# A change to a kernel

A Trainium2 kernel in Tile for eight cores. Each change is traced through the code before it is run; then its result is given, and at the end why.

## The inputs

From the reference program:

~~~python
D_MODEL = 2048
BATCH = 1
SEQ = 256
DEPTH = 1
CHUNK = 64
N_META = 16
META_PAD = (-N_META) % CHUNK
D_HG = D_MODEL // 2
HG_HEADS = 8
HG_DK = D_HG // HG_HEADS
D_S5 = D_MODEL - D_HG
S5_GROUP = 16
S5_GROUPS = D_S5 // S5_GROUP
S5_STATE = 64
D_IN = 4 * D_HG + D_S5
D_FF = 5632
CONV_W = 3
EPS = 1e-6
F_FLOOR = 1e-6
DT_MIN = 1e-3
DT_MAX = 1e-1
kernel_name = "hymba_hgrn2_s5_convffn_block"
_first_inputs = setup_float32
_narrow_inputs = setup_float32
~~~

The reference program's inputs, by name, type and shape, before any split over the cores:

~~~text
x: bfloat16 [1, 256, 2048]
meta_tokens: bfloat16 [16, 2048]
lb_logits: bfloat16 [1, 1024]
norm_mix: bfloat16 [1, 2048]
w_in: bfloat16 [1, 2048, 5120]
hg_norm: bfloat16 [1, 1024]
s5_lambda_re: bfloat16 [1, 64, 64]
s5_lambda_im: bfloat16 [1, 64, 64]
s5_log_step: bfloat16 [1, 64]
s5_b_re: bfloat16 [1, 64, 64, 16]
s5_b_im: bfloat16 [1, 64, 64, 16]
s5_c_re: bfloat16 [1, 64, 16, 64]
s5_c_im: bfloat16 [1, 64, 16, 64]
s5_d: bfloat16 [1, 1024]
w_glu: bfloat16 [1, 1024, 1024]
b_glu: bfloat16 [1, 1024]
s5_norm: bfloat16 [1, 1024]
w_out: bfloat16 [1, 2048, 2048]
norm_ffn: bfloat16 [1, 2048]
w_ffn_gate: bfloat16 [1, 2048, 5632]
w_ffn_up: bfloat16 [1, 2048, 5632]
ffn_conv_w: bfloat16 [1, 3, 5632]
ffn_conv_b: bfloat16 [1, 5632]
w_ffn_down: bfloat16 [1, 5632, 2048]
final_norm: bfloat16 [2048]
~~~

## The kernel

This version passes the check below. Parts that the changes do not touch are left out, as marked.

~~~python
import math
from contextlib import ExitStack
import numpy as np
import ml_dtypes
from concourse import mybir, bass
BF = mybir.dt.bfloat16
F32 = mybir.dt.float32
ALU = mybir.AluOpType
ACT = mybir.ActivationFunctionType
AX = mybir.AxisListType
ET = mybir.EngineType
SH = ("core_a", "core_b", "hbm")
EPS = 1e-6
NT = 272
NF = 258
T0F = 14
LV = (4, 8, 16, 32, 64)
CLIP = 40.0
LMAX = float(np.float32(-math.log(1e-6)))
TWO_PI = 6.2831850
MAGIC = 12582912.0
GELU_C = math.sqrt(2.0 / math.pi)
EXPLN = "natural_log_exp_and_others"
# ... lines 24 to 46 left out
def _consts():
    p = np.arange(128)[:, None]
    t = np.arange(128)[None, :]
    W = []
    M = []
# ... lines 52 to 66 left out
    cf = np.zeros((128, 93), np.float32)
# ... lines 68 to 75 left out
def kernel(tc, ins, outs):
    nc = tc.nc
    V, S, G, T = nc.vector, nc.scalar, nc.gpsimd, nc.tensor
    D = nc.sync
    RG = [list(range(8))]
    es = ExitStack()
    def tt(eng, o, a, b, op):
        return eng.tensor_tensor(out=o, in0=a, in1=b, op=op)
    with es:
        sb = es.enter_context(tc.sbuf_pool(name="sb", bufs=1))
        psp = es.enter_context(tc.psum_pool(name="psp", bufs=8))
        def stp(shape, dt, name):
            return sb.tile(shape, dt, name=name)
        def pst(name, shape=(128, 512), dt=F32):
            return psp.tile(list(shape), dt, name=name, tag="ps")
# ... lines 91 to 108 left out
        cf = stp([128, 93], F32, "cft")
# ... lines 110 to 113 left out
        wout = stp([128, 16, 256], BF, "wout")
        wg = stp([128, 16, 704], BF, "wg")
        wu = stp([128, 16, 704], BF, "wu")
        identf = stp([128, 128], F32, "identf")
# ... lines 118 to 120 left out
        ident = cb1[:, 0:128]
# ... lines 122 to 125 left out
        def st(shape, dt, name):
            return cur[0].tile(shape, dt, name=name)
        win = st([128, 16, 5, 128], BF, "win")
# ... lines 129 to 133 left out
        def xchg(dst, src, a2a=False):
            sem = sems.pop(0)
            kw = dict(rearrange="R p S f -> S p R f") if a2a else dict(repeat="R p f -> S p R f")
            cc.remote_dma_broadcast_einops(dst, src, remote_sem=sem, **kw)
            cc.wait_inc(sem, 16, acquire=[dst])
        big = []
        def hold(i, dep):
            tc.add_manual_dep(i.ins, dep.ins.name,
                              mybir.DependencyInfo(mybir.DependencyClass.Sync, mybir.DependencyReason.DATA),
                              reason="queue order")
        def wload(out, in_):
            i = D.dma_start(out=out, in_=in_)
            big.append(i)
            if len(big) > 3:
                hold(i, big[-4])
            return i
        R_LS, R_NM, R_LR, R_LI = 0, 4, 20, 24
        R_CW, R_CWT, R_CB, R_CBT, R_NF, R_HG, R_BG, R_SN = 0, 15, 18, 23, 24, 26, 27, 28
        VE, VL = 32, 32
# ... lines 153 to 156 left out
        cn = {nm: st([128, 64], BF, "cn" + nm) for nm in ("re", "im")}
# ... lines 158 to 162 left out
        bq = st([128, 2, 4, 4, 32], BF, "bq")
        upad = st([128, 4, NT], BF, "upad")
        gk = st([128, 2, 5, 4, 32], BF, "gk")
        SMM = st([128, NF], BF, "SMM")
        ssq = st([128, 3], F32, "ssq")
        ssm = st([128, 1], F32, "ssm")
        xT = st([128, 16, NT], BF, "xT")
# ... lines 170 to 172 left out
        S.dma_start(out=cb1[:], in_=cb1_d[:, :])
        S.dma_start(out=x0[:], in_=ins["x"][0, 0:128, :])
        S.dma_start(out=x1[:], in_=ins["x"][0, 128:256, :])
# ... lines 176 to 178 left out
        G.dma_start(out=vpe[R_NM:R_NM + 16, :], in_=ins["norm_mix"][0].rearrange("(k p) -> k p", p=128))
        G.dma_start(out=xm[:], in_=ins["meta_tokens"][:, :].rearrange("r (b f) -> (r b) f", b=8))
        G.dma_start(out=cf[:], in_=cf_d[:, :])
        for nm in ("re", "im"):
            G.dma_start(out=cn[nm][:], in_=ins["s5_c_" + nm][0].rearrange("g h s -> (g h) s"))
        for nm in ("re", "im"):
# ... lines 185 to 187 left out
        G.tensor_copy(out=identf[:], in_=ident)
        dcb = st([128, 1], BF, "dcb")
        G.dma_start(out=dcb[:], in_=ins["s5_d"][0].rearrange("(p o) -> p o", o=1))
        wv = ins["w_in"][0].rearrange("(k p) (t c) -> p k t c", p=128, t=5)
        def load_in(j):
            wload(win[:, :, j, :], wv[:, :, j, bass.ds(pid * 128, 128)])
        load_in(4)
        load_in(1)
        load_in(0)
        wload(cb2[:], cb2_d[:, :])
        load_in(2)
        load_in(3)
        D.dma_start(out=vpl[R_BG:R_BG + 1, :], in_=ins["b_glu"][:, :])
        D.dma_start(out=vpl[R_SN:R_SN + 1, :], in_=ins["s5_norm"][:, :])
        D.dma_start(out=vpl[R_HG:R_HG + 1, :], in_=ins["hg_norm"][:, :])
        D.dma_start(out=vpl[R_NF:R_NF + 2, :], in_=ins["norm_ffn"][0].rearrange("(m p) -> m p", p=128))
        wload(wglu[:], ins["w_glu"][0].rearrange("(k p) c -> p k c", p=128))
        for j in range(3):
            D.dma_start(out=vpl[R_CW + 5 * j:R_CW + 5 * j + 5, :],
                        in_=ins["ffn_conv_w"][0, j, 0:640].rearrange("(m p) -> m p", p=128))
        D.dma_start(out=vpl[R_CWT:R_CWT + 3, 0:64], in_=ins["ffn_conv_w"][0, :, 640:704])
        D.dma_start(out=vpl[R_CB:R_CB + 5, :], in_=ins["ffn_conv_b"][0, 0:640].rearrange("(m p) -> m p", p=128))
        D.dma_start(out=vpl[R_CBT:R_CBT + 1, 0:64], in_=ins["ffn_conv_b"][:, 640:704])
        V.memset(kk[:], 0.0)
        V.memset(upad[:], 0.0)
        V.memset(bq[:], 0.0)
        V.memset(gk[:], 0.0)
        V.memset(SMM[:], 0.0)
        V.memset(ssq[:, 0:1], 1.0)
        V.tensor_copy(out=vpe[0:4, :].rearrange("p (g s) -> p g s", g=2),
                      in_=lsr[:].unsqueeze(2).to_broadcast([4, 2, 64]))
        def xtr(k0, src):
            tp = pst("tp", (128, 4, 256), BF)
            for j in range(4):
                T.transpose(tp[:, j, 0:128], src[:, (k0 + j) * 128:(k0 + j + 1) * 128], ident)
            return tp
        def evac_v(k0, tp, c0):
            tt(V, xT[:, k0:k0 + 4, c0:c0 + 128], tp[:, :, 0:128],
               vc(R_NM + k0, 4).unsqueeze(2).to_broadcast([128, 4, 128]), ALU.mult)
        def evac_s(k0, tp, c0):
            for j in range(4):
                S.activation(xT[:, k0 + j, c0:c0 + 128], tp[:, j, 0:128], ACT.Copy, scale=vc(R_NM + k0 + j))
        def f3(a):
            return a.rearrange("p a b -> p (a b)")
        S.activation(junk, x0[:], ACT.Square, accum_out=ssq[:, 1:2])
        tx0 = [xtr(k0, x0) for k0 in (0, 4)]
# ... lines 234 to 237 left out
        V.tensor_copy(out=vt[:], in_=vps[:, 0:VE])
        def vc(r, n=1):
            return vt[:, r:r + n]
        sp_n = [0]
        def t4(n=4):
            sp_n[0] += 1
            return st([128, n], F32, f"sp{sp_n[0]}")
        are, dt_, mm, ang = t4(), t4(), t4(), t4()
        aim = vc(R_LI, 4)
        S.activation(dt_[:], vc(R_LS, 4), ACT.Exp)
        V.tensor_scalar(are[:], vc(R_LR, 4), -1e-4, None, op0=ALU.min)
        tt(V, mm[:], are[:], dt_[:], ALU.mult)
        mk5 = st([128, 4, 5], F32, "mk5")
        tt(V, mk5[:], mm[:].unsqueeze(2).to_broadcast([128, 4, 5]),
           cf[:, 1:6].unsqueeze(1).to_broadcast([128, 4, 5]), ALU.mult)
        th = t4()
        S.activation(th[:], mm[:], ACT.Tanh, scale=0.5)
        S.activation(f3(mk5[:]), f3(mk5[:]), ACT.Exp)
        S.preload_act_table(ACT.Sin)
        tt(V, ang[:], aim, dt_[:], ALU.mult)
        y1, yr = t4(), t4()
        V.tensor_scalar(y1[:], ang[:], 1.0 / (2 * math.pi), None, op0=ALU.mult)
        V.tensor_scalar(yr[:], y1[:], MAGIC, MAGIC, op0=ALU.add, op1=ALU.subtract)
        tt(V, y1[:], y1[:], yr[:], ALU.subtract)
        def turns_a(eng, Y, n0, n):
            tt(eng, Y[:, 0], y1[:].unsqueeze(2).to_broadcast([128, 4, n]),
               cf[:, n0:n0 + n].unsqueeze(1).to_broadcast([128, 4, n]), ALU.mult)
            eng.tensor_scalar(Y[:, 1], Y[:, 0], 0.25, None, op0=ALU.add)
        def turns_b(eng, Y, Yk):
            eng.tensor_scalar(Yk[:], Y[:], MAGIC, MAGIC, op0=ALU.add, op1=ALU.subtract)
            tt(eng, Y[:], Y[:], Yk[:], ALU.subtract)
        def turns_c(Y):
            f4 = Y[:].rearrange("p a b c -> p (a b c)")
            S.activation(f4, f4, ACT.Sin, scale=TWO_PI)
        Ys, Yks = st([128, 2, 4, 6], F32, "Ys"), st([128, 2, 4, 6], F32, "Yks")
        Yb, Ykb = st([128, 2, 4, 68], F32, "Yb"), st([128, 2, 4, 68], F32, "Ykb")
        turns_a(V, Ys, 0, 6)
        turns_b(V, Ys, Yks)
        turns_c(Ys)
        sn, cs = Ys[:, 0], Ys[:, 1]
        turns_a(G, Yb, 6, 68)
        turns_b(G, Yb, Ykb)
        S.activation(junk, x1[:], ACT.Square, accum_out=ssq[:, 2:3])
        S.activation(junk[:, 0:256], xm[:], ACT.Square, accum_out=ssm[:])
        evac_v(0, tx0[0], 16)
        evac_v(4, tx0[1], 16)
        tpm = pst("tpm", (128, 2, 512), BF)
        for m in range(2):
            T.transpose(tpm[:, m, 0:128], xm[:, m * 128:(m + 1) * 128], ident)
        for m in range(2):
            tt(V, xT[:, :, 0:16].rearrange("p (b m) t -> p m b t", m=2)[:, m],
               tpm[:, m, 0:128].rearrange("p (t b) -> p b t", b=8),
               vc(R_NM, 16).rearrange("p (b m) -> p m b", m=2)[:, m].unsqueeze(2).to_broadcast([128, 8, 16]), ALU.mult)
        evac_v(8, tx0[2], 16)
        cw = st([128, 2, 2, 64], BF, "cw")
        for i, nm in enumerate(("re", "im")):
            for h in range(2):
                V.tensor_scalar(cw[:, i, h, :], cn[nm][:], cf[:, 74 + h:75 + h], None, op0=ALU.mult)
        mps = pst("mps")
        ups = pst("ups")
        tx1 = [xtr(k0, x1) for k0 in (0, 4, 8, 12)]
        T.matmul(mps[0:16, 0:1], lhsT=cf[:, 77:93], rhs=ssm[:], start=True, stop=True)
        evac_s(12, tx0[3], 16)
        Ybb = st([128, 2, 4, 68], BF, "Ybb")
        S.activation(Ybb[:].rearrange("p a b c -> p (a b c)"), Yb[:].rearrange("p a b c -> p (a b c)"), ACT.Sin, scale=TWO_PI)
        snT, csT = Ybb[:, 0], Ybb[:, 1]
        evac_s(8, tx1[2], 144)
        evac_s(12, tx1[3], 144)
        S.preload_act_table_set(EXPLN)
        Ar = st([128, 4, 5], F32, "Ar")
        Ai = st([128, 4, 5], F32, "Ai")
        nAr = st([128, 4, 5], F32, "nAr")
        nAi = st([128, 4, 5], F32, "nAi")
        mag = mk5[:, :, 1]
        xre, s2, den, t1_, t2_, zr, zi = t4(), t4(), t4(), t4(), t4(), t4(), t4()
        tt(V, Ar[:], mk5[:], cs[:, :, 1:6], ALU.mult)
        tt(V, Ai[:], mk5[:], sn[:, :, 1:6], ALU.mult)
        tt(V, den[:], are[:], are[:], ALU.mult)
        tt(V, t1_[:], aim, aim, ALU.mult)
        tt(V, s2[:], sn[:, :, 0], sn[:, :, 0], ALU.mult)
        V.scalar_tensor_tensor(out=xre[:], in0=mag, scalar=1.0, in1=th[:], op0=ALU.add, op1=ALU.mult)
        V.tensor_copy(out=ssq[0:16, 0:1], in_=mps[0:16, 0:1])
        evac_v(0, tx1[0], 144)
        evac_v(4, tx1[1], 144)
        tt(V, den[:], den[:], t1_[:], ALU.add)
        V.scalar_tensor_tensor(out=s2[:], in0=s2[:], scalar=2.0, in1=mag, op0=ALU.mult, op1=ALU.mult)
        def rstd_of(out, ss, n):
            S.activation(out, ss, ACT.Ln, scale=1.0 / n, bias=epst)
            S.activation(out, out, ACT.Exp, scale=-0.5)
        def rstd_pow(out, ss, n, shape):
            G.tensor_scalar(out, ss, 1.0 / n, EPS, op0=ALU.mult, op1=ALU.add)
            tt(G, out, out, mhalf[:].to_broadcast(shape), ALU.pow)
        rst = st([128, 3], F32, "rst")
        rstd_pow(rst[:], ssq[:], 2048.0, [128, 3])
        dg = st([128, 3, 128], F32, "dg")
        MT = ((0, 16), (16, 128), (144, 128))
        for i, (c0, n) in enumerate(MT):
            G.tensor_scalar(dg[:, i, 0:n], identf[:, 0:n], rst[:, i:i + 1], None, op0=ALU.mult)
        tt(V, xre[:], xre[:], s2[:], ALU.subtract)
        V.reciprocal(den[:], den[:])
        xim = Ai[:, :, 1]
        w1 = st([128, 4, 4], F32, "w1")
        w2 = st([128, 4, 4], F32, "w2")
        Wr = st([128, 4, 4], F32, "Wr")
        Wi = st([128, 4, 4], F32, "Wi")
        tt(V, zr[:], xre[:], are[:], ALU.mult)
        tt(V, t1_[:], xim, aim, ALU.mult)
        tt(V, zi[:], xim, are[:], ALU.mult)
        tt(V, t2_[:], xre[:], aim, ALU.mult)
        tt(V, zr[:], zr[:], t1_[:], ALU.add)
        tt(V, zi[:], zi[:], t2_[:], ALU.subtract)
        tt(V, zr[:], zr[:], den[:], ALU.mult)
        tt(V, zi[:], zi[:], den[:], ALU.mult)
        zrb = zr[:].unsqueeze(2).to_broadcast([128, 4, 4])
        zib = zi[:].unsqueeze(2).to_broadcast([128, 4, 4])
        tt(V, Wr[:], zrb, Ar[:, :, 0:4], ALU.mult)
        tt(V, w1[:], zib, Ai[:, :, 0:4], ALU.mult)
        tt(V, Wi[:], zrb, Ai[:, :, 0:4], ALU.mult)
        tt(V, w2[:], zib, Ar[:, :, 0:4], ALU.mult)
        tt(V, Wr[:], Wr[:], w1[:], ALU.subtract)
        tt(V, Wi[:], Wi[:], w2[:], ALU.add)
        for k in range(16):
            T.matmul(ups[:, 0:144], lhsT=win[:, k, 4, :], rhs=xT[:, k, 0:144], start=(k == 0), stop=(k == 15))
        rsb = st([128, NT], F32, "rsb")
        cps = pst("cps", (128, 1024), BF)
        for i in range(2):
            T.transpose(cps[:, i * 128:(i + 1) * 128], cw[:, i].rearrange("p a b -> p (a b)"), ident)
        def ups2(ks):
            for k in ks:
                T.matmul(ups[:, 144:272], lhsT=win[:, k, 4, :], rhs=xT[:, k, 144:272], start=(k == 0), stop=(k == 15))
        ups2(range(12))
        rps = pst("rps")
        for i, (c0, n) in enumerate(MT):
            T.matmul(rps[:, c0:c0 + n], lhsT=onesf[:], rhs=dg[:, i, 0:n], start=True, stop=True)
        ups2(range(12, 16))
        S.copy(rsb[:], rps[:, 0:NT])
        TB = (0, 16, 144)
        def tokmajor(ps, j, i):
            c0 = TB[i]
            for k in range(16):
                T.matmul(ps[:, i * 128:(i + 1) * 128], lhsT=xT[:, k, c0:c0 + 128], rhs=win[:, k, j, :],
                         start=(k == 0), stop=(k == 15))
        fps = pst("fps")
        tokmajor(fps, 1, 1)
        mq = st([128, 4, 4, 68], F32, "mq")
        pv = mq[:].rearrange("p a b c -> p a (b c)")[:, :, 0:256].rearrange("p a (k b h) -> p a k b h", k=4, b=4)
        pg = Ykb[:].rearrange("p a b c -> p a (b c)")[:, :, 0:256].rearrange("p a (k b h) -> p a k b h", k=4, b=4)
        def kp(a):
            return a.rearrange("p a k -> p k a").unsqueeze(3).to_broadcast([128, 4, 4, 16])
        def pb(a):
            return a.unsqueeze(1).to_broadcast([128, 4, 4, 16])
        def halves(eng, dst, a, b, op):
            for h in range(2):
                ps, cs_ = slice(64 * h, 64 * h + 64), slice(16 * h, 16 * h + 16)
                tt(eng, dst[ps, :, :, cs_], a[ps], b[ps], op)
        br, bi = pb(bcp["re"][:]), pb(bcp["im"][:])
        tt(G, pv[:, 2], kp(Wr[:]), bi, ALU.mult)
        tt(G, pv[:, 3], kp(Wi[:]), br, ALU.mult)
        tt(V, pv[:, 0], kp(Wr[:]), br, ALU.mult)
        tt(V, pv[:, 1], kp(Wi[:]), bi, ALU.mult)
        halves(V, bq[:, 0], pv[:, 0], pv[:, 1], ALU.subtract)
        halves(G, bq[:, 1], pv[:, 2], pv[:, 3], ALU.add)
        u16 = st([128, NT], BF, "u16")
        tt(V, u16[:], ups[:, 0:NT], rsb[:], ALU.mult)
        for p in range(4):
            ps = slice(32 * p, 32 * p + 32)
            if p < 2:
                V.tensor_copy(out=upad[ps, p, :], in_=u16[ps, :])
            else:
                S.copy(upad[ps, p, :], u16[ps, :])
        bps = pst("bps", (128, 2, 512), BF)
        bqT = st([128, 2, 4, 128], BF, "bqT")
        for i in range(2):
            for k in range(4):
                T.transpose(bps[:, i, k * 128:(k + 1) * 128], bq[:, i, k].rearrange("p a b -> p (a b)"), ident)
            if i:
                S.copy(bqT[:, i].rearrange("p k s -> p (k s)"), bps[:, i])
            else:
                V.tensor_copy(out=bqT[:, i].rearrange("p k s -> p (k s)"), in_=bps[:, i])
        ccp = st([128, 2, 4, 16], BF, "ccp")
        for i in range(2):
            cv = cps[:, i * 128:(i + 1) * 128].rearrange("p (a b) -> p a b", a=4)
            for h in range(2):
                ps, cs_ = slice(64 * h, 64 * h + 64), slice(16 * h, 16 * h + 16)
                S.copy(ccp[ps, i], cv[ps, :, cs_])
                S.activation(gk[ps, i, 0, :, cs_], cv[ps, :, cs_], ACT.Copy, scale=1.0 if i == 0 else -1.0)
        tokmajor(fps, 1, 2)
        rm = st([128, 1], F32, "rm")
        rmp = pst("rmp")
        T.matmul(rmp[:, 0:1], lhsT=rsb[:, 0:128], rhs=identf[:, 0:1], start=True, stop=True)
        S.copy(rm[:], rmp[:, 0:1])
        R4 = st([128, 4, 68], F32, "R4")
        G.tensor_copy(out=R4[:], in_=mk5[:, :, 4:5].to_broadcast([128, 4, 68]))
        G.memset(R4[:, :, 0:1], 0.0)
        G.tensor_scalar(nAr[:], Ar[:], -1.0, None, op0=ALU.mult)
        G.tensor_scalar(nAi[:], Ai[:], -1.0, None, op0=ALU.mult)
        dcf = t4(1)
        G.tensor_copy(out=dcf[:], in_=dcb[:])
        G.tensor_scalar(kk[:, 4, :], identf[:], dcf[:], None, op0=ALU.mult)
        cr, ci = pb(ccp[:, 0]), pb(ccp[:, 1])
        tt(G, pg[:, 0], kp(Ar[:, :, 1:5]), cr, ALU.mult)
# ... lines 439 to 451 left out
        def v3(a):
            return a[:, 0:272].rearrange("p (a c) -> p a c", a=4)
        Et = st([128, 3, 128], F32, "Et")
        Lt = st([128, 3, 128], F32, "Lt")
        Ft = st([128, 3, 128], F32, "Ft")
        Lh = st([128, 3, 128], BF, "Lh")
        kt_ = st([128, 3, 128], BF, "kt_")
        def fz(i, ps):
            V.tensor_scalar(Et[:, i, :], ps[:, i * 128:(i + 1) * 128], rm[:] if i == 0 else rst[:, i:i + 1], -CLIP,
                            op0=ALU.mult, op1=ALU.max)
        def fchain(a, b):
            S.activation(f3(Et[:, a:b]), f3(Et[:, a:b]), ACT.Exp, scale=-1.0)
            S.activation(f3(Lt[:, a:b]), f3(Et[:, a:b]), ACT.Ln, bias=1.0)
            S.activation(f3(Ft[:, a:b]), f3(Lt[:, a:b]), ACT.Exp, scale=-1.0)
# ... lines 466 to 470 left out
        tt(V, m1, v3(vv[0]), csT, ALU.mult)
        tt(V, m4, v3(vv[0]), snT, ALU.mult)
        V.tensor_scalar(Lh[:, 1:3], Lt[:, 1:3], LMAX, None, op0=ALU.min)
        tt(V, m2, v3(vv[1]), snT, ALU.mult)
        tt(V, m3, v3(vv[1]), csT, ALU.mult)
        tt(V, m1, m1, m2, ALU.add)
        fz(0, fpm)
        fchain(0, 1)
        gs = st([128, 2, 4, 68], BF, "gs")
        V.tensor_tensor_scan(f3(gs[:, 0]), f3(R4[:]), f3(m1), 0.0, ALU.mult, ALU.add)
        tt(V, m3, m3, m4, ALU.subtract)
        V.tensor_scalar(Lh[:, 0], Lt[:, 0], LMAX, None, op0=ALU.min)
        V.tensor_tensor_scan(f3(gs[:, 1]), f3(R4[:]), f3(m3), 0.0, ALU.mult, ALU.add)
        xs = st([128, 2, 4, 68], BF, "xs")
        tt(G, kt_[:, 1:3], Et[:, 1:3], Ft[:, 1:3], ALU.mult)
        tt(V, m1, gs[:, 0], csT, ALU.mult)
        tt(V, m3, gs[:, 0], snT, ALU.mult)
        tt(V, m4, gs[:, 1], csT, ALU.mult)
        tt(V, m2, gs[:, 1], snT, ALU.mult)
        tt(V, xs[:, 0], m1, m2, ALU.subtract)
        tt(V, kt_[:, 0], Et[:, 0], Ft[:, 0], ALU.mult)
        tt(V, xs[:, 1], m3, m4, ALU.add)
        EX = st([128, 2, 8, 128], BF, "EX")
        EB = st([128, 2, 128], BF, "EB")
        EM = st([128, 2, 16], BF, "EM")
        def decay(i, hb_):
            xp = pst("xp")
            if hb_ == 1 and i == 1:
                T.matmul(xp[:, 0:384], lhsT=Lh[:, 2, :], rhs=Wc[:, 512:896], start=True, stop=True)
                T.matmul(xp[:, 384:512], lhsT=Lh[:, 2, :], rhs=Wc[:, 768:896], start=True, stop=False)
                T.matmul(xp[:, 384:512], lhsT=Lh[:, 1, :], rhs=ones_b, start=False, stop=True)
            else:
                T.matmul(xp[:], lhsT=Lh[:, 1 + i, :], rhs=Wc[:, 512 * hb_:512 * hb_ + 512], start=True, stop=True)
            S.activation(f3(EX[:, i, 4 * hb_:4 * hb_ + 4, :]), xp[:], ACT.Exp, scale=-1.0)
            if hb_ == 0:
                S.activation(EB[:, i, :], xp[:, 0:128], ACT.Exp)
# ... lines 507 to 509 left out
        qps = pst("qps")
        def qmm(ks):
            for k in ks:
                T.matmul(qps[:, 0:NT], lhsT=win[:, k, 0, :], rhs=xT[:, k, :], start=(k == 0), stop=(k == 15))
        qmm(range(8))
        xmp = pst("xmp")
        T.matmul(xmp[:, 0:32], lhsT=Lh[:, 0, :], rhs=Wm, start=True, stop=True)
        S.activation(f3(EM[:]), xmp[:, 0:32], ACT.Exp, scale=-1.0)
        decay(1, 1)
        S.preload_act_table(ACT.Gelu_apprx_tanh)
        qmm(range(8, 16))
        ips = pst("ips")
        for k in range(16):
            T.matmul(ips[:, 0:NT], lhsT=win[:, k, 2, :], rhs=xT[:, k, :], start=(k == 0), stop=(k == 15))
        kps = pst("kps")
        for p in range(4):
            for i in range(2):
                T.matmul(kps[32 * p:32 * p + 32, 0:128], lhsT=bq[:, i, 0, p, :], rhs=gk[:, i, 0:4, p, :],
                         start=(i == 0), stop=(i == 1))
        for p in range(4):
            S.copy(kk[32 * p:32 * p + 32, 0:4, 32 * p:32 * p + 32],
                   kps[32 * p:32 * p + 32, 0:128].rearrange("q (k o) -> q k o", k=4))
        yps = pst("yps")
        yv = yps[:, 0:NT].rearrange("p (c j) -> p c j", j=4)
        uv = u16[:].rearrange("p (c j) -> p c j", j=4)
        T.matmul(yps[:, 0:NT], lhsT=kk[:, 4, :], rhs=u16[:], start=True, stop=False)
        for k in range(4):
            T.matmul(yv[:, :, k:4], lhsT=kk[:, k, :], rhs=uv[:, :, 0:4 - k], start=False, stop=False)
        for i in range(2):
            for j in range(4):
                for p in range(4):
                    T.matmul(yv[32 * p:32 * p + 32, 1:68, j], lhsT=gk[:, i, j + 1, p, :], rhs=xs[:, i, p, 0:67],
                             start=False, stop=(j == 3 and i == 1))
        qz = st([128, NT], F32, "qz")
        tt(V, qz[:], qps[:, 0:NT], rsb[:], ALU.mult)
        kTp = pst("kTp", (128, 1024), BF)
        T.transpose(kTp[:, 0:16], kt_[:, 0, :], ident[:, 0:16])
        T.transpose(kTp[:, 16:144], kt_[:, 1, :], ident)
        T.transpose(kTp[:, 144:272], kt_[:, 2, :], ident)
        kT = st([128, NT], BF, "kT")
        V.tensor_copy(out=kT[:], in_=kTp[:, 0:NT])
        def silu2(z, out, name, gain=None):
            th_ = st([128, NT], F32, name)
            S.activation(th_[:], z, ACT.Tanh, scale=0.5)
            if gain is None:
                V.scalar_tensor_tensor(out=out, in0=th_[:], scalar=1.0, in1=z, op0=ALU.add, op1=ALU.mult)
            else:
                V.tensor_scalar(th_[:], th_[:], 1.0, gain, op0=ALU.add, op1=ALU.mult)
                tt(V, out, th_[:], z, ALU.mult)
        y16 = st([128, NF], BF, "y16")
        qT = st([128, NT], BF, "qT")
        silu2(qz[:], qT[:], "qth")
        S.activation(y16[:], yps[:, T0F:NT], ACT.Gelu_apprx_tanh)
        xchg(yall[:], y16[:])
        vps_l = pst("vpsl", (128, 1024), BF)
        T.transpose(vps_l[:, 0:VL], vpl[:, :], ident[0:VL, 0:VL])
        vtl = stp([128, VL], F32, "vtl")
        def vl(r, n=1):
            return vtl[:, r:r + n]
        V.tensor_copy(out=vtl[:], in_=vps_l[:, 0:VL])
        iT = st([128, NT], BF, "iT")
        V.scalar_tensor_tensor(out=iT[:], in0=ips[:, 0:NT], scalar=0.5, in1=rsb[:], op0=ALU.mult, op1=ALU.mult)
        hgh = t4(1)
        V.tensor_scalar(hgh[:], vl(R_HG), 0.5, None, op0=ALU.mult)
        sg2 = t4(1)
        V.tensor_scalar(sg2[:], vl(R_SN), 0.5, None, op0=ALU.mult)
        hb = t4(1)
        V.tensor_scalar(hb[:], vl(R_BG), 0.5, None, op0=ALU.mult)
        gops = pst("gops")
# ... lines 579 to 583 left out
        Vt = st([128, 3, 128], BF, "Vt")
        S.copy(f3(Vt[:]), itp[:, 0:384])
        QK = st([128, 2, 7, 128], BF, "QK")
        qv = qT[:, 16:272].rearrange("p (i t) -> p i t", i=2)
        kv = kT[:, 16:272].rearrange("p (i t) -> p i t", i=2)
        km = st([128, 128], BF, "km")
        qm = st([128, 128], BF, "qm")
        qM = st([128, 256], BF, "qM")
        kM = st([128, 2, 16], BF, "kM")
        def hv(a, h, half):
            return a.rearrange("p (b x h) -> p b x h", x=2, h=h)[:, :, half, :]
        def qk(eng, i, l, half, src):
            h = LV[l]
            tt(eng, hv(QK[:, i, 2 + l, :], h, half), hv(EX[:, i, 1 + l, :], h, half), hv(src[:, i, :], h, half), ALU.mult)
        for l in range(3):
            qk(G, 0, l, 0, kv)
        for l in range(3):
            qk(G, 1, l, 0, kv)
        for l in range(3, 5):
            qk(G, 0, l, 0, kv)
        tt(G, km[:], EX[:, 0, 7, :], kv[:, 0, :], ALU.mult)
        for l in range(3, 5):
            qk(G, 1, l, 0, kv)
        tt(G, kM[:], EM[:], kT[:, 0:16].unsqueeze(1).to_broadcast([128, 2, 16]), ALU.mult)
        G.memset(kM[:, 1, 15:16], 0.0)
        for i in range(2):
            tt(V, QK[:, i, 1, :], EB[:, i, :], kv[:, i, :], ALU.mult)
        for i in range(2):
            tt(V, QK[:, i, 0, :], EX[:, i, 0, :], qv[:, i, :], ALU.mult)
            for l in range(3):
                qk(V, i, l, 1, qv)
        for i in range(2):
            for l in range(3, 5):
                qk(V, i, l, 1, qv)
        tt(V, qm[:], EX[:, 1, 6, :], qv[:, 1, :], ALU.mult)
        tt(V, qM[:, 0:128], EX[:, 0, 6, :], qv[:, 0, :], ALU.mult)
        tt(V, qM[:, 128:256], EX[:, 1, 7, :], qv[:, 1, :], ALU.mult)
        gz = st([128, NT], F32, "gz")
        tt(V, gz[:], gops[:, 0:NT], rsb[:], ALU.mult)
        y16s = st([128, NF], BF, "y16s")
        V.tensor_scalar(y16s[:], y16[:], sg2[:], None, op0=ALU.mult)
        SM = st([128, 2, 6, 128], BF, "SM")
        Mk3 = Mk.rearrange("p (l t) -> p l t", l=6)
# ... lines 627 to 653 left out
        V.scalar_tensor_tensor(out=y2g[:], in0=gt[:], scalar=1.0, in1=y16s[:], op0=ALU.add, op1=ALU.mult)
        xchg(sall[:], y2g[:])
        y2 = st([128, NF], BF, "y2")
        V.scalar_tensor_tensor(out=y2[:], in0=gt[:], scalar=1.0, in1=y16[:], op0=ALU.add, op1=ALU.mult)
        sq2 = st([128, NF], BF, "sq2")
        tt(V, sq2[:], y2[:], y2[:], ALU.mult)
        TO = (0, 65, 130)
        def tok_sums(srcs, name):
            ps = pst("tsp")
            for i, o in enumerate(TO):
                for n, s in enumerate(srcs):
                    T.matmul(ps[:, i:i + 1], lhsT=s[:, o:o + 128], rhs=ones_b[:, 0:1],
                             start=(n == 0), stop=(n == len(srcs) - 1))
            o = st([128, 3], F32, name)
            V.tensor_copy(out=o[:], in_=ps[:, 0:3])
            return o
        def rstd_bcast(sall_, n, name, pw):
# ... lines 671 to 678 left out
            for i in range(3):
                r0 = 86 * i - TO[i]
                V.tensor_scalar(d[:, i, :], identf[:, r0:r0 + 86], ss[:, i:i + 1], None, op0=ALU.mult)
                T.matmul(ps[:, 86 * i:86 * i + 86], lhsT=onesf[:], rhs=d[:, i, :], start=True, stop=True)
            o = stp([128, NF], F32, name + "b")
            S.copy(o[:], ps[:, 0:NF])
            return o
        ops_ = pst("ops_")
        T.matmul(ops_[:, 0:NF], lhsT=Vt[:, 0, :], rhs=SMM[:], start=True, stop=False)
        for l in range(6):
            T.matmul(ops_[:, 2:130], lhsT=Vt[:, 1, :], rhs=SM[:, 0, l, :], start=False, stop=False)
        T.matmul(ops_[:, 130:258], lhsT=Vt[:, 1, :], rhs=S01[:], start=False, stop=False)
        for l in range(6):
            T.matmul(ops_[:, 130:258], lhsT=Vt[:, 2, :], rhs=SM[:, 1, l, :], start=False, stop=(l == 5))
        osq = st([128, NF], BF, "osq")
        S.activation(osq[:], ops_[:, 0:NF], ACT.Square)
        ssum = tok_sums([sq2], "ssum")
        xchg(ssa[:], ssum[:])
        og = st([128, NF], F32, "og")
        tt(V, og[:], ops_[:, 0:NF], gsl[:, T0F:NT], ALU.mult)
        onp = pst("onp")
        T.matmul(onp[:, 0:NF], lhsT=ones_b, rhs=osq[:], start=True, stop=True)
        orr = st([128, NF], F32, "orr")
        rstd_of(orr[:], onp[:, 0:NF], 128.0)
        hg = st([128, NF], BF, "hg")
        tt(V, hg[:], og[:], orr[:], ALU.mult)
        xchg(hall[:], hg[:])
        wload(wout[:, 8:16, :], ins["w_out"][0, 1024:2048].rearrange("(k p) c -> p k c", p=128))
        wload(wout[:, 0:8, :], ins["w_out"][0, 0:1024].rearrange("(k p) c -> p k c", p=128))
        for c0, c1 in ((0, 384), (384, 704)):
            for w, nm in ((wg, "w_ffn_gate"), (wu, "w_ffn_up")):
                for q in range(4):
                    wload(w[:, 4 * q:4 * q + 4, c0:c1],
                          ins[nm][0, 512 * q:512 * q + 512, c0:c1].rearrange("(k p) c -> p k c", p=128))
        sp5 = [pst("sp50"), pst("sp51")]
        hps = [pst("hps0"), pst("hps1")]
        for m in range(2):
            co = pidT * 256 + m * 128
            T.matmul(hps[m][:, 2:130], lhsT=x0[:, bass.ds(co, 128)], rhs=ident, start=True, stop=False)
            T.matmul(hps[m][:, 0:2].unsqueeze(1), lhsT=xm[:, m * 128:(m + 1) * 128],
                     rhs=ident.rearrange("p (t b) -> p b t", b=8)[:, bass.ds(pidT, 1), 14:16], start=False, stop=False)
            T.matmul(hps[m][:, 130:258], lhsT=x1[:, bass.ds(co, 128)], rhs=ident, start=False, stop=False)
        for m in range(2):
            c = slice(m * 128, m * 128 + 128)
            for k in range(8):
                T.matmul(sp5[m][:, 0:NF], lhsT=wout[:, 8 + k, c], rhs=sall[:, k, :], start=(k == 0), stop=(k == 7))
        rs5 = rstd_bcast(ssa, 1024.0 * 4.0, "rs5", False)
        for m in range(2):
# ... lines 727 to 737 left out
        for m in range(2):
            h2i = V.scalar_tensor_tensor(out=h2g[m][:], in0=hps[m][:, 0:NF], scalar=vl(R_NF + m), in1=h2n[:, m, :],
                                   op0=ALU.mult, op1=ALU.add)
            xchg(h2a[m][:], h2g[m][:])
            tt(V, h2[:, m, :], h2t[:, m, :], hps[m][:, 0:NF], ALU.add)
            S.activation(hsq[:, m, :], h2[:, m, :], ACT.Square)
        S.preload_act_table(ACT.Silu)
        hsum = tok_sums([hsq[:, 0], hsq[:, 1]], "hsum")
# ... lines 746 to 750 left out
        gut = st([128, 16, 128], BF, "gut")
        fnb = st([128, 256], BF, "fnb")
        V.memset(wd[64:128, 5, :], 0.0)
        for q in range(5):
            wi = wload(wd[:, q, :], ins["w_ffn_down"][0, 128 * q:128 * q + 128, :])
            if q == 0:
                hold(wi, h2i)
        wload(wd[0:64, 5, :], ins["w_ffn_down"][0, 640:704, :])
        D.dma_start(out=fnb[:], in_=ins["final_norm"][:].partition_broadcast(128))
        act = st([128, 6, 256], BF, "act")
        V.memset(act[64:128, 5, :], 0.0)
        def lhs(m, up, k):
            if m == 5:
                return gut[:, k, :]
            return (wu if up else wg)[:, k, m * 128:(m + 1) * 128]
        def gu(jobs):
            for par in range(2):
                for ps, m, up in jobs:
                    for n, k in enumerate(range(par, 16, 2)):
                        rh = h2a[par][:, k // 2, :]
                        T.matmul(ps[:, 0:256] if up else ps[:, 0:NF], lhsT=lhs(m, up, k),
                                 rhs=rh[:, 2:NF] if up else rh,
                                 start=(par == 0 and n == 0), stop=(par == 1 and n == 7))
        def ffn_epi(m, gp, up):
# ... lines 775 to 778 left out
            P = slice(0, 128 if m < 5 else 64)
            def vr(r, rt):
                r = r + m if m < 5 else rt
                return vtl[P, r:r + 1]
            ca = lb2.tile([128, NF], F32, name="ca")
            c0_ = lb2.tile([128, 256], F32, name="c0_")
            sl = lb2.tile([128, 256], BF, name="sl")
            ub = lb2.tile([128, 256], BF, name="ub")
# ... lines 787 to 798 left out
        G.tensor_copy(out=gut[:, :, 0:64], in_=wg[:, :, 640:704])
        G.tensor_copy(out=gut[:, :, 64:128], in_=wu[:, :, 640:704])
# ... lines 801 to 814 left out
        RD = [(red[0], 0, True), (red[0], 128, False), (red[1], 0, True), (red[2], 0, True)]
        for n, (rp, c0, st_) in enumerate(RD):
# ... lines 817 to 823 left out
        def down_mm(dp, i, f0, ms):
            for m in ms:
                T.matmul(dp[:], lhsT=act[:, m, 128 * i:128 * i + 128], rhs=wdv[:, m, :, f0:f0 + 64],
                         start=(m == 0), stop=(m == 5))
        def down_ev(snd, dp, hf):
            o = snd[:, :, 64 * hf:64 * hf + 64]
            iv = dp[:].rearrange("p (s f) -> p s f", s=8)
            if hf:
                V.tensor_copy(out=o, in_=iv)
            else:
                S.copy(o, iv)
# ... lines 835 to 861 left out
        def reduce(i, n):
            rp = red[i]
            for r in range(8):
                T.matmul(rp[:, 128 * n:128 * n + 128], lhsT=ident, rhs=rec[i][n][:, r, :], start=False,
                         stop=(n == 1 - i and r == 7))
        def reduce_l(hf):
            for r in range(8):
                T.matmul(red[2][:, 64 * hf:64 * hf + 64], lhsT=ident, rhs=recl[hf][:, r, :], start=False,
                         stop=(hf == 1 and r == 7))
        fss = [st([128, 3], F32, f"fss{i}") for i in range(2)]
        fj = st([128, 256], F32, "fj")
        def fin_send(i):
            S.activation(fj[:], red[i][:, 0:256], ACT.Square, accum_out=zo[i][:, 128:129])
            tt(V, zo[i][:, 0:128].bitcast(BF), red[i][:, 0:256], fnb[:], ALU.mult)
            xchg(za[i][:], zo[i][:])
        def fin_stat(i, ss):
            fs = st([128, 1], F32, f"fs{i}")
            V.tensor_reduce(out=fs[:], in_=ss.rearrange("p r o -> p (r o)"), axis=AX.X, op=ALU.add)
            rstd_of(fs[:], fs[:], 2048.0)
            return fs
        def store(i, c0, c1, oo, eng):
            eng.dma_start(out=outs[0][0, 128 * i:128 * i + 128, c0:c1], in_=oo)
        def early():
            reduce(0, 0)
            reduce(0, 1)
            fin_send(0)
# ... lines 888 to 909 left out
        for h in range(2):
            R_ = slice(4 * h, 4 * h + 4)
# ... lines 912 to 915 left out
~~~

## The check

Each version is built for the chip and then run in the instruction-level simulator with its race detector on. The run must end, and the outputs must be finite and agree with the reference within bounds. A version can fail by a data race, a semaphore race, a deadlock, NaN or inf, wrong values, a read of memory that it has not written, or a refusal by the build. The simulator fills memory that was never written with NaN and refuses most reads of bytes that still belong to an earlier tile. Tile gives a tile its slot at its first write; tiles of one tag take their slots in the order in which the code first writes them, while other ready work may be reordered; a deadlock over slots is found when the kernel is built.

## Change 1, to the kernel above

~~~diff
--- before.py
+++ after.py
@@ -202,6 +202,20 @@
         D.dma_start(out=vpl[R_HG:R_HG + 1, :], in_=ins["hg_norm"][:, :])
         D.dma_start(out=vpl[R_NF:R_NF + 2, :], in_=ins["norm_ffn"][0].rearrange("(m p) -> m p", p=128))
         wload(wglu[:], ins["w_glu"][0].rearrange("(k p) c -> p k c", p=128))
+        def lwout(h):
+            return wout[:, 8 * h:8 * h + 8, :], ins["w_out"][0, 1024 * h:1024 * h + 1024].rearrange("(k p) c -> p k c", p=128)
+        def lgu(w, nm, q, c0, c1):
+            return (w[:, 4 * q:4 * q + 4, c0:c1],
+                    ins[nm][0, 512 * q:512 * q + 512, c0:c1].rearrange("(k p) c -> p k c", p=128))
+        late = [lwout(0)]
+        late += [lgu(w, nm, q, c0, c1) for c0, c1 in ((0, 384), (384, 704))
+                 for w, nm in ((wg, "w_ffn_gate"), (wu, "w_ffn_up")) for q in range(4)]
+        def issue(n, dep):
+            for j in range(n):
+                wi = wload(*late.pop(0))
+                if j == 0:
+                    hold(wi, dep)
+        wload(*lwout(1))
         for j in range(3):
             D.dma_start(out=vpl[R_CW + 5 * j:R_CW + 5 * j + 5, :],
                         in_=ins["ffn_conv_w"][0, j, 0:640].rearrange("(m p) -> m p", p=128))
@@ -255,6 +269,8 @@
         S.activation(f3(mk5[:]), f3(mk5[:]), ACT.Exp)
         S.preload_act_table(ACT.Sin)
         tt(V, ang[:], aim, dt_[:], ALU.mult)
+        den = t4()
+        tt(V, den[:], are[:], are[:], ALU.mult)
         y1, yr = t4(), t4()
         V.tensor_scalar(y1[:], ang[:], 1.0 / (2 * math.pi), None, op0=ALU.mult)
         V.tensor_scalar(yr[:], y1[:], MAGIC, MAGIC, op0=ALU.add, op1=ALU.subtract)
@@ -271,12 +287,22 @@
             S.activation(f4, f4, ACT.Sin, scale=TWO_PI)
         Ys, Yks = st([128, 2, 4, 6], F32, "Ys"), st([128, 2, 4, 6], F32, "Yks")
         Yb, Ykb = st([128, 2, 4, 68], F32, "Yb"), st([128, 2, 4, 68], F32, "Ykb")
+        Ar = st([128, 4, 5], F32, "Ar")
+        Ai = st([128, 4, 5], F32, "Ai")
+        nAr = st([128, 4, 5], F32, "nAr")
+        nAi = st([128, 4, 5], F32, "nAi")
+        mag = mk5[:, :, 1]
+        xre, s2, t1_, t2_, zr, zi = t4(), t4(), t4(), t4(), t4(), t4()
+        V.scalar_tensor_tensor(out=xre[:], in0=mag, scalar=1.0, in1=th[:], op0=ALU.add, op1=ALU.mult)
         turns_a(V, Ys, 0, 6)
+        tt(V, t1_[:], aim, aim, ALU.mult)
         turns_b(V, Ys, Yks)
         turns_c(Ys)
         sn, cs = Ys[:, 0], Ys[:, 1]
+        tt(V, den[:], den[:], t1_[:], ALU.add)
+        V.reciprocal(den[:], den[:])
         turns_a(G, Yb, 6, 68)
-        turns_b(G, Yb, Ykb)
+        G.tensor_scalar(Ykb[:], Yb[:], MAGIC, MAGIC, op0=ALU.add, op1=ALU.subtract)
         S.activation(junk, x1[:], ACT.Square, accum_out=ssq[:, 2:3])
         S.activation(junk[:, 0:256], xm[:], ACT.Square, accum_out=ssm[:])
         evac_v(0, tx0[0], 16)
@@ -289,38 +315,11 @@
                tpm[:, m, 0:128].rearrange("p (t b) -> p b t", b=8),
                vc(R_NM, 16).rearrange("p (b m) -> p m b", m=2)[:, m].unsqueeze(2).to_broadcast([128, 8, 16]), ALU.mult)
         evac_v(8, tx0[2], 16)
-        cw = st([128, 2, 2, 64], BF, "cw")
-        for i, nm in enumerate(("re", "im")):
-            for h in range(2):
-                V.tensor_scalar(cw[:, i, h, :], cn[nm][:], cf[:, 74 + h:75 + h], None, op0=ALU.mult)
         mps = pst("mps")
         ups = pst("ups")
         tx1 = [xtr(k0, x1) for k0 in (0, 4, 8, 12)]
         T.matmul(mps[0:16, 0:1], lhsT=cf[:, 77:93], rhs=ssm[:], start=True, stop=True)
-        evac_s(12, tx0[3], 16)
-        Ybb = st([128, 2, 4, 68], BF, "Ybb")
-        S.activation(Ybb[:].rearrange("p a b c -> p (a b c)"), Yb[:].rearrange("p a b c -> p (a b c)"), ACT.Sin, scale=TWO_PI)
-        snT, csT = Ybb[:, 0], Ybb[:, 1]
-        evac_s(8, tx1[2], 144)
-        evac_s(12, tx1[3], 144)
-        S.preload_act_table_set(EXPLN)
-        Ar = st([128, 4, 5], F32, "Ar")
-        Ai = st([128, 4, 5], F32, "Ai")
-        nAr = st([128, 4, 5], F32, "nAr")
-        nAi = st([128, 4, 5], F32, "nAi")
-        mag = mk5[:, :, 1]
-        xre, s2, den, t1_, t2_, zr, zi = t4(), t4(), t4(), t4(), t4(), t4(), t4()
-        tt(V, Ar[:], mk5[:], cs[:, :, 1:6], ALU.mult)
-        tt(V, Ai[:], mk5[:], sn[:, :, 1:6], ALU.mult)
-        tt(V, den[:], are[:], are[:], ALU.mult)
-        tt(V, t1_[:], aim, aim, ALU.mult)
-        tt(V, s2[:], sn[:, :, 0], sn[:, :, 0], ALU.mult)
-        V.scalar_tensor_tensor(out=xre[:], in0=mag, scalar=1.0, in1=th[:], op0=ALU.add, op1=ALU.mult)
         V.tensor_copy(out=ssq[0:16, 0:1], in_=mps[0:16, 0:1])
-        evac_v(0, tx1[0], 144)
-        evac_v(4, tx1[1], 144)
-        tt(V, den[:], den[:], t1_[:], ALU.add)
-        V.scalar_tensor_tensor(out=s2[:], in0=s2[:], scalar=2.0, in1=mag, op0=ALU.mult, op1=ALU.mult)
         def rstd_of(out, ss, n):
             S.activation(out, ss, ACT.Ln, scale=1.0 / n, bias=epst)
             S.activation(out, out, ACT.Exp, scale=-0.5)
@@ -329,12 +328,19 @@
             tt(G, out, out, mhalf[:].to_broadcast(shape), ALU.pow)
         rst = st([128, 3], F32, "rst")
         rstd_pow(rst[:], ssq[:], 2048.0, [128, 3])
-        dg = st([128, 3, 128], F32, "dg")
-        MT = ((0, 16), (16, 128), (144, 128))
-        for i, (c0, n) in enumerate(MT):
-            G.tensor_scalar(dg[:, i, 0:n], identf[:, 0:n], rst[:, i:i + 1], None, op0=ALU.mult)
+        tt(G, Yb[:], Yb[:], Ykb[:], ALU.subtract)
+        evac_s(12, tx0[3], 16)
+        evac_s(8, tx1[2], 144)
+        evac_s(12, tx1[3], 144)
+        Ybb = st([128, 2, 4, 68], BF, "Ybb")
+        S.activation(Ybb[:].rearrange("p a b c -> p (a b c)"), Yb[:].rearrange("p a b c -> p (a b c)"), ACT.Sin, scale=TWO_PI)
+        snT, csT = Ybb[:, 0], Ybb[:, 1]
+        S.preload_act_table_set(EXPLN)
+        tt(V, Ar[:], mk5[:], cs[:, :, 1:6], ALU.mult)
+        tt(V, Ai[:], mk5[:], sn[:, :, 1:6], ALU.mult)
+        tt(V, s2[:], sn[:, :, 0], sn[:, :, 0], ALU.mult)
+        V.scalar_tensor_tensor(out=s2[:], in0=s2[:], scalar=2.0, in1=mag, op0=ALU.mult, op1=ALU.mult)
         tt(V, xre[:], xre[:], s2[:], ALU.subtract)
-        V.reciprocal(den[:], den[:])
         xim = Ai[:, :, 1]
         w1 = st([128, 4, 4], F32, "w1")
         w2 = st([128, 4, 4], F32, "w2")
@@ -356,20 +362,23 @@
         tt(V, w2[:], zib, Ar[:, :, 0:4], ALU.mult)
         tt(V, Wr[:], Wr[:], w1[:], ALU.subtract)
         tt(V, Wi[:], Wi[:], w2[:], ALU.add)
+        evac_v(0, tx1[0], 144)
+        dg = st([128, 3, 128], F32, "dg")
+        MT = ((0, 16), (16, 128), (144, 128))
+        for i, (c0, n) in enumerate(MT):
+            V.tensor_scalar(dg[:, i, 0:n], identf[:, 0:n], rst[:, i:i + 1], None, op0=ALU.mult)
+        evac_v(4, tx1[1], 144)
         for k in range(16):
             T.matmul(ups[:, 0:144], lhsT=win[:, k, 4, :], rhs=xT[:, k, 0:144], start=(k == 0), stop=(k == 15))
         rsb = st([128, NT], F32, "rsb")
-        cps = pst("cps", (128, 1024), BF)
-        for i in range(2):
-            T.transpose(cps[:, i * 128:(i + 1) * 128], cw[:, i].rearrange("p a b -> p (a b)"), ident)
         def ups2(ks):
             for k in ks:
                 T.matmul(ups[:, 144:272], lhsT=win[:, k, 4, :], rhs=xT[:, k, 144:272], start=(k == 0), stop=(k == 15))
-        ups2(range(12))
+        ups2(range(4))
         rps = pst("rps")
         for i, (c0, n) in enumerate(MT):
             T.matmul(rps[:, c0:c0 + n], lhsT=onesf[:], rhs=dg[:, i, 0:n], start=True, stop=True)
-        ups2(range(12, 16))
+        ups2((8, 9, 10, 11, 4, 5, 6, 7, 12, 13, 14, 15))
         S.copy(rsb[:], rps[:, 0:NT])
         TB = (0, 16, 144)
         def tokmajor(ps, j, i):
@@ -395,10 +404,10 @@
         tt(G, pv[:, 3], kp(Wi[:]), br, ALU.mult)
         tt(V, pv[:, 0], kp(Wr[:]), br, ALU.mult)
         tt(V, pv[:, 1], kp(Wi[:]), bi, ALU.mult)
-        halves(V, bq[:, 0], pv[:, 0], pv[:, 1], ALU.subtract)
         halves(G, bq[:, 1], pv[:, 2], pv[:, 3], ALU.add)
         u16 = st([128, NT], BF, "u16")
-        tt(V, u16[:], ups[:, 0:NT], rsb[:], ALU.mult)
+        tt(V, u16[:], ups[:, 0:NT], rps[:, 0:NT], ALU.mult)
+        halves(V, bq[:, 0], pv[:, 0], pv[:, 1], ALU.subtract)
         for p in range(4):
             ps = slice(32 * p, 32 * p + 32)
             if p < 2:
@@ -407,13 +416,21 @@
                 S.copy(upad[ps, p, :], u16[ps, :])
         bps = pst("bps", (128, 2, 512), BF)
         bqT = st([128, 2, 4, 128], BF, "bqT")
-        for i in range(2):
+        def bqtr(i):
             for k in range(4):
                 T.transpose(bps[:, i, k * 128:(k + 1) * 128], bq[:, i, k].rearrange("p a b -> p (a b)"), ident)
-            if i:
-                S.copy(bqT[:, i].rearrange("p k s -> p (k s)"), bps[:, i])
-            else:
-                V.tensor_copy(out=bqT[:, i].rearrange("p k s -> p (k s)"), in_=bps[:, i])
+        bqtr(0)
+        V.tensor_copy(out=bqT[:, 0].rearrange("p k s -> p (k s)"), in_=bps[:, 0])
+        tokmajor(fps, 1, 2)
+        bqtr(1)
+        S.copy(bqT[:, 1].rearrange("p k s -> p (k s)"), bps[:, 1])
+        cw = st([128, 2, 2, 64], BF, "cw")
+        for i, nm in enumerate(("re", "im")):
+            for h in range(2):
+                V.tensor_scalar(cw[:, i, h, :], cn[nm][:], cf[:, 74 + h:75 + h], None, op0=ALU.mult)
+        cps = pst("cps", (128, 1024), BF)
+        for i in range(2):
+            T.transpose(cps[:, i * 128:(i + 1) * 128], cw[:, i].rearrange("p a b -> p (a b)"), ident)
         ccp = st([128, 2, 4, 16], BF, "ccp")
         for i in range(2):
             cv = cps[:, i * 128:(i + 1) * 128].rearrange("p (a b) -> p a b", a=4)
@@ -421,7 +438,6 @@
                 ps, cs_ = slice(64 * h, 64 * h + 64), slice(16 * h, 16 * h + 16)
                 S.copy(ccp[ps, i], cv[ps, :, cs_])
                 S.activation(gk[ps, i, 0, :, cs_], cv[ps, :, cs_], ACT.Copy, scale=1.0 if i == 0 else -1.0)
-        tokmajor(fps, 1, 2)
         rm = st([128, 1], F32, "rm")
         rmp = pst("rmp")
         T.matmul(rmp[:, 0:1], lhsT=rsb[:, 0:128], rhs=identf[:, 0:1], start=True, stop=True)
@@ -482,14 +498,13 @@
         V.tensor_scalar(Lh[:, 0], Lt[:, 0], LMAX, None, op0=ALU.min)
         V.tensor_tensor_scan(f3(gs[:, 1]), f3(R4[:]), f3(m3), 0.0, ALU.mult, ALU.add)
         xs = st([128, 2, 4, 68], BF, "xs")
-        tt(G, kt_[:, 1:3], Et[:, 1:3], Ft[:, 1:3], ALU.mult)
         tt(V, m1, gs[:, 0], csT, ALU.mult)
         tt(V, m3, gs[:, 0], snT, ALU.mult)
         tt(V, m4, gs[:, 1], csT, ALU.mult)
         tt(V, m2, gs[:, 1], snT, ALU.mult)
         tt(V, xs[:, 0], m1, m2, ALU.subtract)
-        tt(V, kt_[:, 0], Et[:, 0], Ft[:, 0], ALU.mult)
         tt(V, xs[:, 1], m3, m4, ALU.add)
+        tt(V, kt_[:], Et[:], Ft[:], ALU.mult)
         EX = st([128, 2, 8, 128], BF, "EX")
         EB = st([128, 2, 128], BF, "EB")
         EM = st([128, 2, 16], BF, "EM")
@@ -511,16 +526,16 @@
         def qmm(ks):
             for k in ks:
                 T.matmul(qps[:, 0:NT], lhsT=win[:, k, 0, :], rhs=xT[:, k, :], start=(k == 0), stop=(k == 15))
-        qmm(range(8))
+        qmm(range(16))
         xmp = pst("xmp")
         T.matmul(xmp[:, 0:32], lhsT=Lh[:, 0, :], rhs=Wm, start=True, stop=True)
         S.activation(f3(EM[:]), xmp[:, 0:32], ACT.Exp, scale=-1.0)
         decay(1, 1)
         S.preload_act_table(ACT.Gelu_apprx_tanh)
-        qmm(range(8, 16))
         ips = pst("ips")
-        for k in range(16):
-            T.matmul(ips[:, 0:NT], lhsT=win[:, k, 2, :], rhs=xT[:, k, :], start=(k == 0), stop=(k == 15))
+        def imm(ks):
+            for k in ks:
+                T.matmul(ips[:, 0:NT], lhsT=win[:, k, 2, :], rhs=xT[:, k, :], start=(k == 0), stop=(k == 15))
         kps = pst("kps")
         for p in range(4):
             for i in range(2):
@@ -529,6 +544,13 @@
         for p in range(4):
             S.copy(kk[32 * p:32 * p + 32, 0:4, 32 * p:32 * p + 32],
                    kps[32 * p:32 * p + 32, 0:128].rearrange("q (k o) -> q k o", k=4))
+        kTp = pst("kTp", (128, 1024), BF)
+        T.transpose(kTp[:, 0:16], kt_[:, 0, :], ident[:, 0:16])
+        T.transpose(kTp[:, 16:144], kt_[:, 1, :], ident)
+        T.transpose(kTp[:, 144:272], kt_[:, 2, :], ident)
+        kT = st([128, NT], BF, "kT")
+        V.tensor_copy(out=kT[:], in_=kTp[:, 0:NT])
+        imm(range(8))
         yps = pst("yps")
         yv = yps[:, 0:NT].rearrange("p (c j) -> p c j", j=4)
         uv = u16[:].rearrange("p (c j) -> p c j", j=4)
@@ -542,12 +564,6 @@
                              start=False, stop=(j == 3 and i == 1))
         qz = st([128, NT], F32, "qz")
         tt(V, qz[:], qps[:, 0:NT], rsb[:], ALU.mult)
-        kTp = pst("kTp", (128, 1024), BF)
-        T.transpose(kTp[:, 0:16], kt_[:, 0, :], ident[:, 0:16])
-        T.transpose(kTp[:, 16:144], kt_[:, 1, :], ident)
-        T.transpose(kTp[:, 144:272], kt_[:, 2, :], ident)
-        kT = st([128, NT], BF, "kT")
-        V.tensor_copy(out=kT[:], in_=kTp[:, 0:NT])
         def silu2(z, out, name, gain=None):
             th_ = st([128, NT], F32, name)
             S.activation(th_[:], z, ACT.Tanh, scale=0.5)
@@ -559,8 +575,10 @@
         y16 = st([128, NF], BF, "y16")
         qT = st([128, NT], BF, "qT")
         silu2(qz[:], qT[:], "qth")
-        S.activation(y16[:], yps[:, T0F:NT], ACT.Gelu_apprx_tanh)
+        y16i = S.activation(y16[:], yps[:, T0F:NT], ACT.Gelu_apprx_tanh)
         xchg(yall[:], y16[:])
+        issue(3, y16i)
+        imm(range(8, 16))
         vps_l = pst("vpsl", (128, 1024), BF)
         T.transpose(vps_l[:, 0:VL], vpl[:, :], ident[0:VL, 0:VL])
         vtl = stp([128, VL], F32, "vtl")
@@ -595,25 +613,18 @@
         def qk(eng, i, l, half, src):
             h = LV[l]
             tt(eng, hv(QK[:, i, 2 + l, :], h, half), hv(EX[:, i, 1 + l, :], h, half), hv(src[:, i, :], h, half), ALU.mult)
-        for l in range(3):
+        for l in range(5):
             qk(G, 0, l, 0, kv)
-        for l in range(3):
+        for l in range(5):
             qk(G, 1, l, 0, kv)
-        for l in range(3, 5):
-            qk(G, 0, l, 0, kv)
         tt(G, km[:], EX[:, 0, 7, :], kv[:, 0, :], ALU.mult)
-        for l in range(3, 5):
-            qk(G, 1, l, 0, kv)
         tt(G, kM[:], EM[:], kT[:, 0:16].unsqueeze(1).to_broadcast([128, 2, 16]), ALU.mult)
         G.memset(kM[:, 1, 15:16], 0.0)
         for i in range(2):
             tt(V, QK[:, i, 1, :], EB[:, i, :], kv[:, i, :], ALU.mult)
         for i in range(2):
             tt(V, QK[:, i, 0, :], EX[:, i, 0, :], qv[:, i, :], ALU.mult)
-            for l in range(3):
-                qk(V, i, l, 1, qv)
-        for i in range(2):
-            for l in range(3, 5):
+            for l in range(5):
                 qk(V, i, l, 1, qv)
         tt(V, qm[:], EX[:, 1, 6, :], qv[:, 1, :], ALU.mult)
         tt(V, qM[:, 0:128], EX[:, 0, 6, :], qv[:, 0, :], ALU.mult)
@@ -691,7 +702,7 @@
         for l in range(6):
             T.matmul(ops_[:, 130:258], lhsT=Vt[:, 2, :], rhs=SM[:, 1, l, :], start=False, stop=(l == 5))
         osq = st([128, NF], BF, "osq")
-        S.activation(osq[:], ops_[:, 0:NF], ACT.Square)
+        tt(V, osq[:], ops_[:, 0:NF], ops_[:, 0:NF], ALU.mult)
         ssum = tok_sums([sq2], "ssum")
         xchg(ssa[:], ssum[:])
         og = st([128, NF], F32, "og")
@@ -701,15 +712,9 @@
         orr = st([128, NF], F32, "orr")
         rstd_of(orr[:], onp[:, 0:NF], 128.0)
         hg = st([128, NF], BF, "hg")
-        tt(V, hg[:], og[:], orr[:], ALU.mult)
+        hgi = tt(V, hg[:], og[:], orr[:], ALU.mult)
         xchg(hall[:], hg[:])
-        wload(wout[:, 8:16, :], ins["w_out"][0, 1024:2048].rearrange("(k p) c -> p k c", p=128))
-        wload(wout[:, 0:8, :], ins["w_out"][0, 0:1024].rearrange("(k p) c -> p k c", p=128))
-        for c0, c1 in ((0, 384), (384, 704)):
-            for w, nm in ((wg, "w_ffn_gate"), (wu, "w_ffn_up")):
-                for q in range(4):
-                    wload(w[:, 4 * q:4 * q + 4, c0:c1],
-                          ins[nm][0, 512 * q:512 * q + 512, c0:c1].rearrange("(k p) c -> p k c", p=128))
+        issue(6, hgi)
         sp5 = [pst("sp50"), pst("sp51")]
         hps = [pst("hps0"), pst("hps1")]
         for m in range(2):
@@ -751,10 +756,9 @@
         gut = st([128, 16, 128], BF, "gut")
         fnb = st([128, 256], BF, "fnb")
         V.memset(wd[64:128, 5, :], 0.0)
+        issue(len(late), h2i)
         for q in range(5):
             wi = wload(wd[:, q, :], ins["w_ffn_down"][0, 128 * q:128 * q + 128, :])
-            if q == 0:
-                hold(wi, h2i)
         wload(wd[0:64, 5, :], ins["w_ffn_down"][0, 640:704, :])
         D.dma_start(out=fnb[:], in_=ins["final_norm"][:].partition_broadcast(128))
         act = st([128, 6, 256], BF, "act")
~~~

### Trace

1. Hunks in the diff's order.
 - Weight loads: `lwout`, `lgu`, the list `late` (1 + 16 entries), `issue`, and an early `wload(*lwout(1))` into `wout[:, 8:16]`. Queue SP, list `big`.
 - S5 setup: `den`, `xre`, `t1_`, `Ar`, `Ai` and the reciprocal move earlier; the tiles are small.
 - The G subtraction on `Yb` is split from `turns_b` and moved down.
 - `cw` moves down; `evac_s`, `evac_v`, `Ybb` and the table preload are reordered; `dg` goes from G to V.
 - `ups2` is reordered; `cps` moves down, tag "ps".
 - `u16` reads `rps` in place of `rsb`; `halves` moves after it.
 - `bqtr(0)`, `tokmajor(fps, 1, 2)` and `bqtr(1)` are interleaved.
 - `kt_` becomes one V product.
 - `qmm` is whole; `imm` is split; `kTp` moves ahead of `yps`.
 - `issue(3, y16i)`; the `qk` loops are merged.
 - `osq` goes from a ScalarE Square to a V product of `ops_` with itself.
 - `issue(6, hgi)`, then `issue(len(late), h2i)` before `wd`.

2. Weight loads: is each part loaded once and before its use? `late` holds `lwout(0)` first, then 2 column ranges × 2 matrices × 4 quarters = 16, making 17. `issue(3, ...)` leaves 14, `issue(6, ...)` leaves 8, and `issue(len(late), h2i)` fixes its count at 8 before the pops, leaving 0.
 `lwout(0)` covers rows 0 to 1023 into `wout[:, 0:8]` and `lwout(1)` rows 1024 to 2047 into `wout[:, 8:16]`, exactly the old pair. The `sp5` matmuls read `wout[:, 8 + k, c]`, written by the early load. All 16 gate/up loads precede `gut` and `gu` in code.

3. Do the holds form a cycle? `hold(wi, y16i)` waits on a ScalarE activation that reads `yps`; `yps` needs `kk`, `u16`, `gk` and `xs`, none of which comes from `late`. `hgi` needs `og` and `orr`, and again nothing visible from `late`.
 `h2i` needs `hps`. The `wout` halves that may feed it are held by nothing later than `y16i`: `lwout(0)` is the first entry popped. The eight loads held on `h2i` are the second column range, 384 to 704, which `gu` reads afterwards. No cycle appears in the printed lines. `wd` quarter 0 loses its direct hold but follows the held entries on the same queue, and Tile tracks its data dependencies.

4. S5 scalars: who writes before the reads? `den` takes `are*are`, then adds `t1_ = aim*aim`, then is inverted. It is next read at `tt(V, zr[:], zr[:], den[:], ALU.mult)`. `t1_` is rewritten as `xim*aim` only after the add. `xre` reads `mag` (from `mk5` after its Exp) and `th`, both written above. `s2` squares the sine, is scaled by 2·`mag`, and is then subtracted. The algebra is unchanged.
 `Ykb` is written by the G `tensor_scalar` and consumed by the later G subtraction before the Sin into `Ybb`; `pg`, a view of `Ykb`, is used only later. That closes.

5. PSUM slots early on: eight slots of tag "ps". Lines 234 to 237 are left out, but `tx0` has at least indices 0 to 3 and `vps` is present. V frees `tx0[0]`, `tx0[1]`, `tpm` and `tx0[2]` in queue order, without needing `tx1`. Then `tx0[3]` and four `tx1` tiles make five, `mps` six and `ups` seven. `mps` is copied to `ssq` before `rst`, so `rps` finds room. The late `evac_s(12, tx0[3], 16)` waits on no later matmul. No slot cycle is seen.

6. `ups2`: trips 0 to 3 need `xT[:, 0:4, 144:272]`, written by `evac_v(0, tx1[0], 144)`. Then `rps` needs `dg`, which V writes before `evac_v(4, ...)`. The rest runs 8 to 11, 4 to 7, 12 to 15: `start` at k = 0 is first, `stop` at k = 15 is last, and all sixteen appear once. The `start` clears bits in the bank of `ups[:, 0:144]`, whose group has already ended; the data stays.

7. `u16`: the line is `tt(V, u16[:], ups[:, 0:NT], rps[:, 0:NT], ALU.mult)`. `ups = pst("ups")` and `rps = pst("rps")` both come from `psp`, a PSUM pool. The old second operand, `rsb`, was an SBUF tile.
 Is a VectorE `tensor_tensor` with both tensor inputs in PSUM legal? The Trainium skill's PSUM page allows a VectorE instruction at most one tensor input from PSUM; given two, the chip reads the second as zeros and raises no error. Neither operand is a pointer scalar, so that exception does not apply: both are [128, 272] streams.
 Tile serialises the ScalarE copy of `rps` against this read by bank, so the fault is the operand rule rather than a collision.

8. Consequence if the instruction were let through with the chip's behaviour: `u16` is 0 everywhere, so `upad` is 0 and `yps` gets zero from both its direct term and its convolution. The S5 branch would vanish, a finite but wrong result. Whether the builder stops it earlier is not printed; the rule is one that a build check on operand spaces can see, as both tiles are known to be PSUM when the instruction is made.

9. `osq`: `tt(V, osq[:], ops_[:, 0:NF], ops_[:, 0:NF], ALU.mult)` also streams two PSUM inputs, here the same tile. The rule counts inputs, not distinct banks, so it breaks likewise; read as zeros it makes `osq` 0 and `orr` about 1/sqrt(EPS). The old ScalarE Square had one input. This is a second instance of the same fault, met later.

10. Remaining places. `kt_` on V reads `Et` and `Ft` for all three indices, after `fz(0, fpm)` and `fchain(0, 1)`; indices 1 and 2 feed `Lh[:, 1:3]` through `Lt` earlier. `kTp` follows `kt_` in code.
 `bqtr(1)` and the V copy of `bps[:, 0]` share one bank; Tile serialises them. `tokmajor(fps, 1, 2)` precedes its readers in the left-out lines as before. `imm(range(8))` and `imm(range(8, 16))` start at 0 and stop at 15, and `iT` follows. `cw` is written before the `cps` transposes. `dg` on V reads SBUF only. The `qk` merge touches the same levels.

11. Weighing. Loads, slots, tile order and setup arithmetic close. The two double-PSUM products are certain on every schedule, and the `u16` one is met first. They break a stated hardware operand rule visible when the instruction is made, so a refusal by the build is the likeliest form. If no check catches it, wrong finite values follow where the simulator reads zeros, and a pass remains only if the simulator reads both operands plainly.

Verdict before the run: the build refuses it (chance of passing: 20 in 100).

### Result

The version was refused by the build.

~~~text
AssertionError: tensor_tensor: in0 and in1 cannot both be in PSUM; an instruction reads at most one non-scalar input from PSUM (copy one to SBUF first)
~~~

## Trying a fix

Steps 7 and 9 found it: the message's in0 and in1 are `ups` and `rps` in the `u16` product, and `ops_` twice in `osq`. Each product needs at most one PSUM input: `rsb` already holds `rps` in SBUF, and ScalarE's Square takes a single input.

~~~diff
--- before.py
+++ after.py
@@ -407,5 +407,5 @@
         halves(G, bq[:, 1], pv[:, 2], pv[:, 3], ALU.add)
         u16 = st([128, NT], BF, "u16")
-        tt(V, u16[:], ups[:, 0:NT], rps[:, 0:NT], ALU.mult)
+        tt(V, u16[:], ups[:, 0:NT], rsb[:], ALU.mult)
         halves(V, bq[:, 0], pv[:, 0], pv[:, 1], ALU.subtract)
         for p in range(4):
@@ -703,5 +703,5 @@
             T.matmul(ops_[:, 130:258], lhsT=Vt[:, 2, :], rhs=SM[:, 1, l, :], start=False, stop=(l == 5))
         osq = st([128, NF], BF, "osq")
-        tt(V, osq[:], ops_[:, 0:NF], ops_[:, 0:NF], ALU.mult)
+        S.activation(osq[:], ops_[:, 0:NF], ACT.Square)
         ssum = tok_sums([sq2], "ssum")
         xchg(ssa[:], ssum[:])
~~~

Both patched lines keep one PSUM input, and `rsb` is fully copied by ScalarE before `u16` in code, so the operand check has nothing left to refuse at printed places. No tile or slot is added. The remaining risk is a fault that the refusal hid: the tag "ps" order with `kTp` ahead of `yps`, or a held weight load ahead of something on the SP queue in a left-out line. The printed lines show neither, so a pass is likely. Chance of passing: 85 in 100.

The patched version passed the check.

The message comes from one instruction and names no tile or line, so it cannot stand for both products as the sentence before the patch has it. In code order the `u16` product comes first, and the build stopped before it reached `osq`, whose two inputs break the rule as the message words it. The patch changed both lines at once, so the pass shows that nothing else in the change is refused; it does not show `osq` refused by itself. The patched version was not run on a chip. The patch cures the fault. The other hunks passed together; none was tested alone.

## Why change 1 failed

The deciding rule is on the Trainium skill's PSUM page: a VectorE instruction takes at most one tensor input from PSUM, pointer scalars not counted. Before the change `rsb`, an SBUF tile, was the second input of the `u16` product, and the Square that wrote `osq` read `ops_` once. The hunks that move `Ybb` and the table preload do not bear on this refusal.

On a chip. The build refuses this version, so no program exists and nothing reaches a chip.

The trace in hindsight. The forecast was right, for the right cause. Step 7 decided it and step 9 named the second instance; the patched version has neither.

Step 8 and the close of step 11 left open whether a build check catches the operand pair; the message settles that it does.

Step 5 rested on left-out lines 234 to 237, and step 10 on left-out readers of `fps`; step 3 covered printed lines only. The pass of the patched version, which keeps the load, `qk`, `imm` and `kTp` changes and the new order of `Ybb`, supports those closings in the simulator.

To carry over. A pointer scalar does not count, and the same PSUM tile named as both inputs counts as two.
